# A change to a kernel

A Trainium2 kernel in raw Bass. Each change is traced through the code before it is run; then its result is given, and at the end why.

## The inputs

From the reference program:

~~~python
D_MODEL = 1024
BATCH = 1
SEQ = 512
DEPTH = 1
CTX_LEN = 256
GRID_W = 64
N_MIXERS = 3
CHUNK = 64
Q_BLOCK = 128
EPS = 1e-6
GDN_HEADS = 8
GDN_DK = D_MODEL // GDN_HEADS
GDN_DV = D_MODEL // GDN_HEADS
GDN_CONV = 5
GDN_IN = 2 * GDN_HEADS * GDN_DK + 2 * GDN_HEADS * GDN_DV + 4 * GDN_HEADS
MLSTM_HEADS = 8
MLSTM_DQK = D_MODEL // (2 * MLSTM_HEADS)
MLSTM_DV = D_MODEL // MLSTM_HEADS
MLSTM_IN = 2 * MLSTM_HEADS * MLSTM_DQK + 2 * MLSTM_HEADS * MLSTM_DV + 4 * MLSTM_HEADS
ATTN_HEADS = 8
ATTN_KV_HEADS = 2
ATTN_GROUP = ATTN_HEADS // ATTN_KV_HEADS
ATTN_DH = D_MODEL // ATTN_HEADS
ATTN_IN = (ATTN_HEADS + 2 * ATTN_KV_HEADS) * ATTN_DH
ROPE_THETA = 10000.0
FFN_DIM = ((8 * D_MODEL // 3 + 127) // 128) * 128
FFN_CONV = 3
F32 = jnp.float32
DEPTH_2 = 2
N_EVEN = (DEPTH_2 + 1) // 2
N_ODD = DEPTH_2 // 2
RMS_EPS = 1e-6
A_HEADS = 8
A_KV_HEADS = 2
A_HEAD_DIM = 64
A_WINDOW = 128
B_HEADS = 4
B_KEY_DIM = 64
B_VAL_DIM = 128
B_GATE_RANK = 16
B_GATE_TAU = 16.0
C_HEADS = 8
def setup_inputs(seed=0):
    out = dict(first_inputs(seed))
    for name, value in second_inputs(seed + 1).items():
        if name != "x":
            out[name + "_2"] = value
    return out
def setup_inputs(seed=0):
    import zlib
    import numpy as np
    out = dict(_drawn_inputs(seed))
    spreads = {}
    factors = {'ctx': 3.246,
     'c_ctx': 4.766,
     'norm1_g': 6.202,
     'norm2_g': 5.191,
     'ffn_conv_b': 7.248,
     'gdn_norm_g': 8.0,
     'norm1_w_2': 2.846,
     'a_q_norm_2': 8.0,
     'a_k_norm_2': 8.0,
     'a_sinks_2': 31.256,
     'b_gate_bias_2': 4.977,
     'b_out_norm_2': 4.889,
     'c_q_norm_2': 8.0,
     'c_k_norm_2': 8.0,
     'moe_b_group_2': 6.79,
     'moe_b_expert_2': 8.0}
    for name, (base, spread) in spreads.items():
        noise = np.random.default_rng([zlib.crc32(name.encode()), seed]).standard_normal(out[name].shape)
        drawn = base * np.exp(spread * noise) if base else spread * noise
        out[name] = jnp.asarray(drawn.astype(out[name].dtype))
    for name, factor in factors.items():
        out[name] = (out[name] * factor).astype(out[name].dtype)
    return out
~~~

## The kernel

This version passes the check below. Parts that the changes do not touch are left out, as marked.

~~~python
import math
import numpy as np
import concourse.bass as bass
import concourse.mybir as mybir
F32 = mybir.dt.float32
I32 = mybir.dt.int32
U32 = mybir.dt.uint32
ALU = mybir.AluOpType
ACT = mybir.ActivationFunctionType
AX = mybir.AxisListType
P = 128
D = 1024
KD = D // P
L = 512
LB = L // P
LC = 256
H = 8
EPS = 1e-6
FFN = 2816
KF = FFN // P
# ... lines 21 to 33 left out
MOE_RING = 14
MOE_SLOT = 2048
NEG = -30000.0
LN_EXP = "natural_log_exp_and_others"
RING = 6
# ... lines 39 to 105 left out
class Engine:
    def __init__(self, nc, name):
        self.sem, self.n = nc.alloc_semaphore(f"{name}_own_step"), 0
# ... lines 109 to 112 left out
class Program:
    def __init__(self, nc, ins, out):
# ... lines 115 to 118 left out
        self.w_loaded = [nc.alloc_semaphore(f"w_loaded{i}") for i in range(RING)]
        self.w_done = nc.alloc_semaphore("w_done")
        self.output_stored = nc.alloc_semaphore("output_stored")
        total = 0
# ... lines 123 to 128 left out
        self.total = 53184
        self.arena = nc.alloc_sbuf_tensor("arena", [P, self.total], F32)
        self.bank = [nc.alloc_psum_tensor(f"bank{i}", [P, 512], F32) for i in range(8)]
# ... lines 132 to 137 left out
        self.ring = self.view(r0, RING, D)
        self.r0 = r0
        top = self.total - 2560
        self.norm_r = [self.cols(top, 512), self.cols(top + 512, 512)]
# ... lines 142 to 147 left out
    def cols(self, off, n):
        assert off + n <= self.total
        return self.arena[:, off:off + n]
# ... lines 151 to 156 left out
    def S(self, name, a=0, b=None):
        off, n = SCOL[name]
        return self.cols(self.s0 + off + a, (n if b is None else b) - a)
    def sem(self, name):
        if name not in self.sems:
            self.sems[name] = self.nc.alloc_semaphore(name)
        return self.sems[name]
# ... lines 164 to 171 left out
        for sem in self.past:
            sp.sem_clear(sem)
    def release_past(self):
        for sem in self.past:
            self.nc.release_semaphore(sem)
        self.past = []
    def load_until(self, eng, end, ahead=RING):
# ... lines 179 to 184 left out
    def tile(self, eng, n):
        eng.wait_ge(self.w_loaded[n % RING], 16 * (n // RING + 1))
        return self.ring[:, n % RING, :].rearrange("p (k m) -> p k m", k=KD)
    def project(self, eng, w, dst, src, ready=None):
        for k in range(KD):
            if ready is not None:
                eng.wait_ge(ready, k + 1)
            mm = eng.matmul(dst, w[:, k, :], src[:, k, :], start=(k == 0), stop=(k == KD - 1))
        return mm
# ... lines 194 to 201 left out
    def begin(self):
# ... lines 203 to 206 left out
        c1 = self.S("c1").rearrange("p (k s) -> p k s", k=KD)
        s = {n: self.sem("begin_" + n) for n in ["consts", "smalls", "x", "ctx", "silu", "cond", "kept", "made", "squares", "added",
                                                 "sums", "rstd", "mods"]}
        w0 = TILE0["mod1"]
        jobs = [(self.h, self.x, L, "x", self.norm_r[0]), (self.hc, self.xc, LC, "ctx", self.norm_r[1])]
        with nc.Block() as block:
# ... lines 213 to 242 left out
            def _(dve):
# ... lines 244 to 255 left out
                for i, name in enumerate(["lat", "ctx"]):
                    dve.tensor_tensor(self.mod[name][:, 0:16], mods[:, :, i], self.S("mod_b", 0, 16), ALU.add).then_inc(s["mods"], 1)
# ... lines 258 to 262 left out
            def _(pe):
# ... lines 264 to 271 left out
                for i in range(4):
                    self.row_product(pe, w0 + 4 * i, self.bank[i], cond, range(4))
                    if i == 2:
                        pe.wait_ge(s["consts"], 16)
                        for j, (dst, src, n, *_) in enumerate(jobs):
                            pe.wait_ge(s["added"], (KD - 1) * (j + 1))
                            pe.matmul(self.bank[5 + j][:, 0:n], self.C("ones"), dst[:, 0, :], start=True, stop=True).then_inc(s["sums"], 1)
# ... lines 279 to 281 left out
                fold(3).then_inc(s["made"], 1)
    def norm_stats(self, name, dst):
        nc = self.nc
        sq, ss = self.sem(name + "_squares"), self.sem(name + "_sums")
        r = self.norm_r[0]
        with nc.Block() as block:
# ... lines 288 to 291 left out
            def _(act):
                act.preload_act_table_set(LN_EXP)
                for k in range(KD):
                    act.activation(dst[:, k, :], self.x[:, k, :], ACT.Square).then_inc(sq, 1)
# ... lines 296 to 308 left out
    def gains(self, dve, gain, scale, factor=None):
        g = self.mod["g1"][:, 0:KD]
        self.dve.after(dve, dve.tensor_scalar(g, scale, 1.0, None, ALU.add))
        last = dve.tensor_tensor(g, g, gain, ALU.mult)
# ... lines 313 to 315 left out
    def scale_steps(self, dve, jobs, scaled):
        for dst, src, n, r, *_ in jobs:
            for k in range(KD):
                dve.tensor_tensor(dst[:, k, :], src[:, k, :], r[:, 0:n], ALU.mult).then_inc(scaled, 1)
    def shift_steps(self, act, jobs, scaled, ready):
        for j, (dst, src, n, r, g, shift) in enumerate(jobs):
            for k in range(KD):
                act.wait_ge(scaled, KD * j + k + 1)
                act.activation(dst[:, k, :], dst[:, k, :], ACT.Identity, scale=g[:, k:k + 1], bias=shift[:, k:k + 1]).then_inc(ready, 1)
    def apply(self, name, job):
        nc = self.nc
        scaled, ready = self.sem(name + "_scaled"), self.sem(name + "_ready")
        with nc.Block() as block:
            @block.sync
            def _(sp):
                self.clear_past(sp)
            @block.vector
            def _(dve):
                self.scale_steps(dve, [job], scaled)
            @block.scalar
# ... lines 336 to 341 stand in the diff
        self.hc = self.view(f + KD * L, KD, LC)
        self.vnat = self.view(f, 6, H * P)
        f += KD * (L + LC)
        self.qT = self.view(f, H, L)
        f += H * L
        self.kT = self.view(f, H, L + LC)
        f += H * (L + LC)
        self.vT = self.view(f, H, L + LC)
        self.knat = self.view(f, 6, H * P)
        f += H * (L + LC)
        self.g_free = f
    def gdn_project(self):
        nc = self.nc
        f = self.g_free
        gbuf = [self.cols(f + 1536 + 512 * i, 512) for i in range(2)]
        wba = self.view(f + 2560, KD, 32)
        self.ba = self.view(f + 2560 + 256, 6, 32)
        w0 = TILE0["gdn_in"]
        wba_in, centre, taps = self.sem("wba_loaded"), self.sem("conv_centre"), self.sem("conv_taps")
        silu_done = self.sem("gdn_silu")
        gate_out, ba_done = [self.software_sem(f"gate_stored{i}") for i in range(2)], self.sem("ba_projected")
        scaled, ready = self.sem("norm1_scaled"), self.sem("norm1_ready")
# ... lines 364 to 377 stand in the diff
        with nc.Block() as block:
            @block.sync
            def _(sp):
                sp.dma_start(wba, self.ins["w_ba"].rearrange("p (k m) -> p k m", k=KD)).then_inc(wba_in, 16)
# ... lines 382 to 403 stand in the diff
                    if m < 24:
                        act.wait_ge(taps, m + 1)
                        x = whole(m)
                        act.activation(x, x, ACT.Silu).then_inc(silu_done, 1)
# ... lines 408 to 430 stand in the diff
                            n, s = dst.shape[1], j - 2
                            lo, hi = max(0, -s), n - max(0, s)
                            last = dve.scalar_tensor_tensor(dst[:, lo:hi], b[:, lo + s:hi + s], conv[:, m, j:j + 1],
                                                            dst[:, lo:hi], ALU.mult, ALU.add)
# ... lines 435 to 442 stand in the diff
                    pool.wait_ge(silu_done, 24 + h + 1)
                    pool.dma_start(self.gate_dram[:, h * L:(h + 1) * L], gbuf[h % 2]).then_inc(gate_out[h % 2], 16)
                for i in range(2):
                    pool.wait_ge(gate_out[i], 16 * H // 2)
    def gdn_prepare(self):
        nc = self.nc
        f = self.g_free
# ... lines 450 to 453 left out
        both, turned_rows = self.view(f, 6, 32), self.cols(f + 192, 768)[0:32, :]
# ... lines 455 to 457 left out
        ba = self.ba.rearrange("p c (d w h) -> p c d w h", d=2, w=2)
        squares, sums = self.sem("qk_squares"), self.sem("qk_sums")
        rstd, scaled = self.sem("qk_rstd"), self.sem("qk_scaled")
# ... lines 461 to 464 left out
        def job(j):
# ... lines 466 to 471 left out
        with nc.Block() as block:
# ... lines 473 to 480 left out
            def _(act):
# ... lines 482 to 487 left out
                def rstds(j):
                    act.wait_ge(sums, j + 1)
                    x, parts = job(j)
# ... lines 491 to 497 left out
                    else:
                        act.activation(sq[j % 2][:, 0:n], sq[j % 2][:, 0:n], ACT.Exp, scale=-0.5).then_inc(rstd, 1)
                for j in range(16):
                    x, _ = job(j)
                    if j >= 2:
                        act.wait_ge(scaled, j - 1)
# ... lines 504 to 547 left out
            def _(dve):
# ... lines 549 to 560 left out
                def keep(n):
                    src, dst, c, g = turns[n]
# ... lines 563 to 572 left out
                total = self.bank[7][:, 0:96].rearrange("p (a b) -> p a b", a=6)
# ... lines 574 to 586 left out
    def gdn_core(self):
# ... lines 588 to 592 left out
        S = self.view(f, 2 * H, P)
# ... lines 594 to 606 left out
        c1, c2 = cond[:, 0:16].rearrange("p (k s) -> p k s", k=KD), cond[:, 16:24].rearrange("p (k s) -> p k s", k=KD)
# ... lines 608 to 613 left out
        bank = lambda b: self.bank[b][:, :].rearrange("p (a b) -> p a b", a=4)
        X, Z, Y, M = [bank(0), bank(1)], [bank(2), bank(3)], [bank(4), bank(5)], [bank(6), bank(7)]
        pairs = [(s, g) for s in range(6) for g in range(2)]
# ... lines 617 to 625 left out
        w0 = TILE0["mod2"]
# ... lines 627 to 642 left out
        with nc.Block() as block:
# ... lines 644 to 862 left out
            def _(dve):
                def gate(p, u):
# ... lines 865 to 945 left out
    def gdn_finish(self):
# ... lines 947 to 949 left out
        gate = self.view(f + H * L, H, L)
        gate_in, x_in = self.sem("gate_loaded"), self.sem("x_reloaded")
        w0 = TILE0["gdn_out"]
        square, rstd, total, scale, normed = self.out_norm(
# ... lines 954 to 992 left out
    def out_norm(self, name, jobs, scratch):
# ... lines 994 to 1005 left out
        def total(pe, j):
# ... lines 1007 to 1010 left out
        def scale(dve, j):
            src, dst, gain, factor = jobs[j]
# ... lines 1013 to 1016 left out
    def out_projection(self, pe, w0, src, first=0):
# ... lines 1018 to 1040 left out
    def residual_squares(self, act):
        done, squared, summed = self.sem("residual_added"), self.sem("residual_squared"), self.sem("residual_summed")
        total = self.sem("residual_total")
# ... lines 1044 to 1051 left out
        act.activation(r, r, ACT.Exp, scale=-0.5)
# ... lines 1053 to 1055 left out
    def ffn(self):
# ... lines 1057 to 1064 left out
        N2, K1, J = L // 2, KD // 2, KF // 2
        ht = self.cols(f, 4 * K1 * N2).rearrange("p (t k n) -> p t k n", t=4, k=K1)
        f += 4 * K1 * N2
        ws = [self.cols(f + 2048 * i, 2048) for i in range(2)]
# ... lines 1069 to 1071 left out
        w0, w1 = TILE0["ffn_in"], TILE0["ffn_out"]
        taps = self.S("fconv").rearrange("p (m j) -> p m j", m=KF)
        centre, conv, silus, acts, made, sums, turned, kept, halves = (self.sem("ffn_" + n) for n in [
            "centre", "conv", "silu", "act", "made", "sums", "turned", "kept", "halves"])
        scaled, ready = self.sem("norm2_scaled"), self.sem("norm2_ready")
        added, squared, gains, totals, weights, both = (self.sem("final_" + n) for n in
                                                        ["added", "squared", "gains", "totals", "weights", "both"])
        lat, even = self.mod["lat"], self.mod["even"]
        job = (h, self.x, L, self.norm_r[0], self.mod["g1"], lat[:, 24:32])
        g2, r1, r12, inv, tmp = self.mod["tmp"][:, 0:KD], self.norm_r[0], self.norm_r[1], self.norm_sq[0], self.norm_sq[1]
        left, right = slice(0, N2), slice(N2, L)
# ... lines 1083 to 1087 left out
        def slot_in(eng, n):
            eng.wait_ge(self.w_loaded[n % RING], 16 * (n // RING + 1))
        with nc.Block() as block:
# ... lines 1091 to 1095 left out
            def _(pe):
                for m in range(KF):
                    up, gate = w0 + 2 * m, w0 + 2 * m + 1
                    wu, wg = (self.ring[:, n % RING, :].rearrange("p (k c) -> p k c", k=KD) for n in (up, gate))
                    s4 = ws[m % 2].rearrange("p (t k c) -> p t k c", t=4, k=K1)
# ... lines 1101 to 1127 left out
                for t in range(KF):
                    w, s4 = blocks(w1 + t), ws[t % 2][:, 0:1024].rearrange("p (t c) -> p t c", t=4)
                    slot_in(pe, w1 + t)
                    parts = [((2 * t + jj) // J, (2 * t + jj) % J, slice(jj * P, jj * P + P)) for jj in range(2)]
# ... lines 1132 to 1159 left out
            def _(act):
                self.shift_steps(act, [job], scaled, ready)
                def silu(m):
                    act.wait_ge(conv, m + 1)
                    act.activation(cv[m % 2], cv[m % 2], ACT.Silu).then_inc(silus, 1)
# ... lines 1165 to 1185 left out
            def _(dve):
# ... lines 1187 to 1212 left out
                def input_sums(b11, b12, b21, b22, out, n):
# ... lines 1214 to 1216 left out
                    dve.tensor_tensor(out[2], b22, b12, ALU.subtract).then_inc(halves, 1)
                    dve.wait_ge(halves, n + 2)
                    dve.tensor_tensor(out[3], b21, out[1], ALU.subtract).then_inc(halves, 1)
                def combine(m):
                    dve.wait_ge(made, m + 1)
                    if m >= 2:
                        dve.wait_ge(acts, m - 1)
                    u2, u3 = cv[m % 2][:, left], cv[m % 2][:, right]
                    P1, P2, P3, P4, P5, P6, P7 = (product(m, p) for p in range(1, 8))
                    self.dve.after(dve, dve.tensor_copy(u2, P1))
                    dve.tensor_tensor(a[:, m, left], u2, P2, ALU.add)
                    self.dve.after(dve, dve.tensor_tensor(a[:, m, right], u2, P6, ALU.add))
                    self.dve.after(dve, dve.tensor_tensor(u3, a[:, m, right], P7, ALU.add))
                    dve.tensor_tensor(a[:, m, right], a[:, m, right], P5, ALU.add)
                    dve.tensor_tensor(gated[m % 2][:, left], u3, P4, ALU.add)
                    dve.tensor_tensor(gated[m % 2][:, right], u3, P5, ALU.add).then_inc(turned, 1)
                    dve.wait_ge(turned, m + 1)
                    dve.tensor_tensor(a[:, m, right], a[:, m, right], P3, ALU.add).then_inc(kept, 1)
# ... lines 1235 to 1244 left out
                dve.tensor_tensor(g2, self.S("final_g"), self.S("final_g"), ALU.mult).then_inc(gains, 1)
                in_sums(0)
                dve.wait_ge(ready, KD)
# ... lines 1248 to 1250 left out
                for m in range(KF):
                    combine(m)
                    dve.wait_ge(centre, m + 1)
# ... lines 1254 to 1256 left out
                    dve.scalar_tensor_tensor(x[:, 0:L - 1], b[:, 1:L], taps[:, m, 2:3], x[:, 0:L - 1],
                                             ALU.mult, ALU.add).then_inc(conv, 1)
# ... lines 1259 to 1266 left out
                for t in range(KF):
                    if 2 * t // J != (2 * t + 2) // J:
                        i = 2 * t // J
                        dve.wait_ge(made, KF + i + 1)
                        P1, P2, P3, P4, P5, P6, P7 = (product(i, p) for p in range(1, 8))
# ... lines 1272 to 1279 left out
                        dve.tensor_tensor(u[1], u[0], P7, ALU.add)
                        self.dve.after(dve, dve.tensor_tensor(u[2], u[0], P5, ALU.add))
                        add(0, right, u[2])
                        add(1, left, u[1])
                        self.dve.after(dve, add(1, right, u[1]))
                        add(0, right, P3).then_inc(added, 1)
                        add(1, left, P4)
                        self.dve.after(dve, add(1, right, P5))
                        dve.engine_nop().then_inc(added, 1)
                        dve.engine_nop().then_inc(kept, 1)
                    if t + 2 < KF:
                        out_sums(t + 2)
                self.gains(dve, self.S("norm1_2", 0, 8), even[:, 8:16], self.S("final_g"))
                dve.wait_ge(weights, 1)
                dve.tensor_tensor(tmp, self.bank[1][:, :], inv, ALU.mult).then_inc(both, 1)
# ... lines 1295 to 1305 stand in the diff
                side_sync(sp)
                self.clear_past(sp)
# ... lines 1308 to 1319 stand in the diff
            @block.scalar
            def _(act):
# ... lines 1322 to 1343 stand in the diff
        jobs, scratch = norms if norms is not None else ([], None)
        square, rstd, total, apply, normed = self.out_norm(name, jobs, scratch) if jobs else [None] * 5
        with nc.Block() as block:
            @block.sync
            def _(sp):
                self.load_until(sp, w0 + KD, ahead=0)
            @block.tensor
            def _(pe):
                if jobs:
                    w = self.tile(pe, w0)
# ... lines 1354 to 1359 left out
                    mm.then_inc(self.w_done, 1)
# ... lines 1361 to 1377 left out
    def band_side(self, layer, band, hankel):
        row = self.cols(self.total - BAND_LEN, BAND_LEN)
        made, kept, turned, copied = (self.sem("band_" + n) for n in ["made", "kept", "turned", "copied"])
        stored, spread = self.software_sem("band_stored"), self.software_sem("band_spread")
        flat = [a.rearrange("p a b -> p (a b)") for a in (band, hankel)]
        def tensor(pe, m):
            if m == 0:
                pe.matmul(self.bank[7][0:H, 0:BAND_LEN], self.S("rel")[0:32, :], self.C("bucket")[0:32, :],
                          start=True, stop=True).then_inc(made, 1)
            if m in (2, 3):
                pe.wait_ge(spread, 16 * (layer + 1))
                for i in (2 * m - 4, 2 * m - 3):
                    if i >= 2:
                        pe.wait_ge(copied, i - 1)
                    pe.matmul(self.bank[6 + i % 2][:, :], self.C("flip"), flat[1][:, 512 * i:512 * i + 512],
                              start=True, stop=True).then_inc(turned, 1)
        def vector(dve, m):
            if m == 0:
                dve.wait_ge(made, 1)
# ... lines 1397 to 1408 left out
    def norm_side(self, name, jobs, ones, width, scratch, bank):
        sq, ss, r, nd = (self.sem(name + n) for n in ["_squares", "_sums", "_rstd", "_normed"])
        t = [self.cols(scratch + 512 * i, 512) for i in range(4)]
        def square(act, j):
            if j >= 2:
                act.wait_ge(ss, j - 1)
            act.activation(t[j % 2], jobs[j][0], ACT.Square).then_inc(sq, 1)
        def rstd(act, j):
# ... lines 1417 to 1421 left out
            act.activation(t[2 + j % 2], t[2 + j % 2], ACT.Exp, scale=-0.5).then_inc(r, 1)
        def total(pe, j):
# ... lines 1424 to 1427 left out
        def scale(dve, j):
            dve.wait_ge(r, j + 1)
            dve.scalar_tensor_tensor(jobs[j][0], jobs[j][0], jobs[j][1], t[2 + j % 2], ALU.mult, ALU.mult).then_inc(nd, 1)
        return square, rstd, total, scale, r
    def turn_side(self, name, groups, bank):
        turned, even, odd = self.sem(name + "_turned"), self.sem(name + "_even_kept"), self.sem(name + "_odd_kept")
        def turn(pe, n):
            if n >= 2:
                pe.wait_ge([even, odd][n % 2], (n - 2) // 2 + 1)
# ... lines 1437 to 1439 left out
        def keep_even(act, n):
            if n % 2 == 0:
                act.wait_ge(turned, n + 1)
                act.activation(groups[n][1], self.bank[bank + n % 2][:, :].rearrange("p (a b) -> p a b", a=4), ACT.Copy).then_inc(even, 1)
        def keep_odd(dve, n):
            if n % 2 == 1:
                dve.wait_ge(turned, n + 1)
                dve.tensor_copy(groups[n][1], self.bank[bank + n % 2][:, :].rearrange("p (a b) -> p a b", a=4)).then_inc(odd, 1)
        return turn, keep_even, keep_odd
    def even_mixer(self):
# ... lines 1450 to 1457 left out
        band = self.view(f, H, 2 * P)
        f += 2048
        o = self.view(f, KD, L)
        f += KD * L
        free = f
        vaT, vbT = self.view(free, 1, L), self.view(free + 512, 4, L)
        w0 = TILE0["even_in"]
        dsts = [qa[:, i, :] for i in range(4)] + [ka[:, 0, :], vaT[:, 0, :]] + [qb[:, i, :] for i in range(2)] + \
            [kb[:, i, :] for i in range(2)] + [vbT[:, i, :] for i in range(4)] + [rb[:, i, :] for i in range(4)]
# ... lines 1467 to 1473 stand in the diff
                         self.S("norm2_2", 0, 8), self.mod["even"][:, 32:40],
                         ([(o[:, 4 + i, :], o[:, 4 + i, :], self.S("b_norm"), rb[:, i, :]) for i in range(4)], free))
    def even_side(self, h, qa, ka, qb, kb, va, vb, vaT, vbT, band, free, even, odd):
        la, t, eb = self.view(free + 12480, 4, 256), self.view(free + 12480 + 1024, 4, 256), self.view(free + 12480 + 2048, 2, L)
        ab = self.cols(free + 12480 + 3072, 512)
        wab, self.blast = self.view(free + 2560, KD, 16), self.view(free + 2688, 2, 8)
        kd = self.view(free + 12480, 2, L)
# ... lines 1481 to 1486 left out
        band_tensor, band_vector, band_gpsimd, band_copied = self.band_side(0, band, self.swa_band)
        square, rstd, total, scale, r = self.norm_side(
# ... lines 1489 to 1494 left out
        def tensor(pe, m):
            band_tensor(pe, m)
            if m == 1:
                pe.wait_ge(s["w"], 16)
                for k in range(KD):
                    mm = pe.matmul(self.bank[4][0:16, :], wab[:, k, :], h[:, k, :], start=(k == 0), stop=(k == KD - 1))
                mm.then_inc(s["ab"], 1)
            if m == 4:
                pe.wait_ge(s["abk"], 1)
                pe.wait_ge(band_copied, 4)
                for b in range(4):
                    mm = pe.matmul(xb[b // 2][:, b % 2, :], ab[0:17, b * P:(b + 1) * P], self.S("gate_up")[0:17, :],
                                   start=True, stop=True)
                mm.then_inc(s["x"], 1)
            if m == 7:
                pe.wait_ge(s["la"], 1)
                for c in range(2):
                    for b in range(4):
                        mm = pe.matmul(cum[c][:, b * P:(b + 1) * P], la[:, b, c * P:(c + 1) * P],
                                       self.C("tri64"), start=True, stop=True)
                mm.then_inc(s["b"], 1)
            if 8 <= m < 13:
                total(pe, m - 8)
            if m >= 13:
                if m == 13:
                    pe.wait_ge(r, 5)
                    pe.wait_ge(odd, 3)
                if m == 14:
                    pe.wait_ge(even, 7)
                    pe.wait_ge(odd, 7)
                turn(pe, m - 13)
        def vector(dve, m):
# ... lines 1527 to 1544 left out
            if m == 8:
                dve.wait_ge(s["eb"], 1)
                dve.wait_ge(odd, 4)
                dve.wait_ge(even, 4)
# ... lines 1549 to 1559 left out
            if m == 10:
                dve.wait_ge(s["ed"], 1)
                dve.wait_ge(even, 5)
                dve.wait_ge(odd, 5)
                self.dve.after(dve, dve.tensor_tensor(kd, kd, kb, ALU.mult))
                dve.tensor_tensor(kb, kb, flat2(t), ALU.mult)
            if 8 <= m < 13:
                scale(dve, m - 8)
            if m >= 13:
                keep_odd(dve, m - 13)
        def scalar(act, m):
            if m == 4:
                act.wait_ge(s["abs"], 1)
                self.act.after(act, act.activation(t, t, ACT.Exp, scale=-1.0))
                act.activation(t, t, ACT.Ln, bias=1.0).then_inc(s["ln"], 1)
            if m == 7:
                act.wait_ge(s["b"], 1)
                for c in range(2):
                    act.activation(eb[:, c, :], cum[c][:, :], ACT.Exp)
                for c in range(2):
                    last = act.activation(flat2(t)[:, c, :], cum[c][:, :], ACT.Exp, scale=-1.0)
                last.then_inc(s["eb"], 1)
                act.wait_ge(odd, 2)
                square(act, 0)
            if 8 <= m < 13:
                if m < 12:
                    square(act, m - 7)
                rstd(act, m - 8)
            if m == 9:
                act.wait_ge(s["ld"], 1)
                act.activation(kd, kd, ACT.Exp).then_inc(s["ed"], 1)
            if m >= 13:
                keep_even(act, m - 13)
        return sync, tensor, vector, scalar, band_gpsimd
    def odd_side(self, q, k, vT, v, band, free, even, odd):
        band_tensor, band_vector, band_gpsimd, band_copied = self.band_side(1, band, self.swa_band)
        square, rstd, total, scale, r = self.norm_side(
            "c_qk", [(q[:, i, :], self.S("c_q")) for i in range(H)] + [(k[:, i, :], self.S("c_k")) for i in range(H)], "ones", P, free, 4)
        turn, keep_even, keep_odd = self.turn_side(
            "odd_v", [([vT[:, 4 * g + i, b * P:(b + 1) * P] for i in range(4)],
                       v[:, b, 512 * g:512 * g + 512].rearrange("p (a b) -> p a b", a=4)) for g in range(2) for b in range(4)], 6)
        def sync(sp):
            pass
        def tensor(pe, m):
            band_tensor(pe, m)
            if m >= 8:
                total(pe, m - 8)
            if m == 20:
                pe.wait_ge(band_copied, 4)
                pe.wait_ge(even, 10)
                pe.wait_ge(odd, 10)
            if m >= 20:
                turn(pe, m - 20)
            if m == 23:
                pe.wait_ge(even, 12)
                pe.wait_ge(odd, 12)
                for n in range(4, 8):
                    turn(pe, n)
        def vector(dve, m):
            band_vector(dve, m)
            if m >= 8:
                scale(dve, m - 8)
            if m >= 20:
                keep_odd(dve, m - 20)
            if m == 23:
                for n in range(4, 8):
                    keep_odd(dve, n)
        def scalar(act, m):
            if m >= 7:
                if m <= 22:
                    act.wait_ge(odd, (m - 6) // 2)
                    square(act, m - 7)
            if m >= 8:
                rstd(act, m - 8)
            if m >= 20:
                keep_even(act, m - 20)
            if m == 23:
                for n in range(4, 8):
                    keep_even(act, n)
        return sync, tensor, vector, scalar, band_gpsimd
    def swa(self, qa, ka, va, band, o, free):
        nc = self.nc
        f = free
# ... lines 1643 to 1647 left out
        s = {n: self.sem("swa_" + n) for n in ["s", "lg", "m", "e", "p", "t", "tk", "o", "ok", "band", "pm"]}
# ... lines 1649 to 1651 left out
        with nc.Block() as block:
# ... lines 1653 to 1688 left out
            def _(pool):
                pool.tensor_tensor(self.swa_band, band,
                                   self.C("swa").rearrange("p (a b) -> p a b", a=1).to_broadcast([P, H, 2 * P]),
                                   ALU.add).then_inc(s["band"], 1)
# ... lines 1693 to 1754 left out
    def gla(self, vb, rb, o, free):
# ... lines 1756 to 1764 left out
        with nc.Block() as block:
# ... lines 1766 to 1828 left out
            def _(act):
                act.activation(rb, rb, ACT.Silu)
                for b in range(4):
                    act.wait_ge(s["o"], 2 * b + 2)
                    for half in range(2):
                        last = act.activation(o[:, 4 + half:8:2, b * P:(b + 1) * P], pair(3 + half), ACT.Copy)
                    last.then_inc(s["ok"], 1)
    def odd_mixer(self):
        f = self.free0
        h = self.view(f, KD, L)
        o = h
        q, k, vT = self.view(f + 4096, H, L), self.view(f + 8192, H, L), self.view(f + 12288, H, L)
        v = self.view(f + 16384, 4, H * P)
        band = self.view(f + 20480, H, 2 * P)
        free = f + 20480 + 2048
# ... lines 1844 to 1850 stand in the diff
    def causal(self, q, k, v, band, o, free):
        nc = self.nc
        pb = [self.cols(free + 512 * i, 512) for i in range(3)]
        pT = [self.view(free + 1536 + 512 * i, 4, P) for i in range(2)]
        st = self.view(free + 2560, 4, 8)
        units = [(n, hh) for n in range(4) for hh in range(H)]
        N = len(units)
        s = {n: self.sem("moba_" + n) for n in ["band", "s", "lg", "m", "e", "p", "t", "tk", "o", "ok"]}
        far = self.cols(free + 2600, 8)
        def width(n):
            return (n + 1) * P
        with nc.Block() as block:
            @block.gpsimd
            def _(pool):
                pool.tensor_copy(far, band[:, :, 0])
                pool.tensor_tensor(self.swa_band, band, self.C("causal").rearrange("p (a b) -> p a b", a=1).to_broadcast([P, H, 2 * P]),
                                   ALU.add).then_inc(s["band"], 1)
# ... lines 1868 to 1901 left out
            def _(dve):
# ... lines 1903 to 1909 left out
                def scale(j):
# ... lines 1911 to 1916 left out
                dve.wait_ge(s["band"], 1)
# ... lines 1918 to 1954 left out
    def route(self, layer):
# ... lines 1956 to 1973 left out
        key, place, base, shift, cap, picked = (new(1, 32) for _ in range(6))
# ... lines 1975 to 2064 left out
        def vector_steps(dve):
# ... lines 2066 to 2092 left out
            c2 = counts
# ... lines 2094 to 2169 left out
    def experts(self, layer, gate):
# ... lines 2171 to 2173 left out
        ring = self.view(f + 8192, MOE_RING, MOE_SLOT)
# ... lines 2175 to 2210 left out
        def slot_in(eng, n):
            eng.wait_ge(loaded[n % MOE_RING], 16 * (n // MOE_RING + 1))
            return ring[:, n % MOE_RING, :]
        with nc.Block() as block:
# ... lines 2215 to 2267 left out
            def _(pe):
# ... lines 2269 to 2279 left out
                def hidden(i, quarters):
                    parts = seq[i][2]
# ... lines 2282 to 2303 left out
                def output(i):
                    parts = seq[i][2]
# ... lines 2306 to 2627 left out
def lay_out(i):
# ... lines 2629 to 2655 left out
    taps = lambda w, n: w.T.reshape(n, P, -1).transpose(1, 0, 2).reshape(P, -1)
    sm = {"c1": np.stack([columns(i["c"][0]), columns(i["c_ctx"])], 2).reshape(P, 16),
          "mod_b": np.concatenate([columns(i["b_mod"][0]), columns(i["ada_b_2"])], 1), "norm1_g": columns(i["norm1_g"][0]), "norm2_g": columns(i["norm2_g"][0]),
          "final_g": columns(i["final_norm_g"]), "conv5": taps(i["gdn_conv_w"][0], 24),
# ... lines 2660 to 2692 left out
~~~

## The check

Each version is built for the chip and then run in the instruction-level simulator with its race detector on. The run must end, and the outputs must be finite and agree with the reference within bounds. A version can fail by a data race, a semaphore race, a deadlock, NaN or inf, wrong values, a read of memory that it has not written, or a refusal by the build. The simulator fills memory that was never written with NaN and refuses most reads of bytes that still belong to an earlier tile. The race detector takes semaphore waits and drains, with what follows from them, as order. Queue order serves between TensorE's matmuls and transposes, except in the row-tile case below; on another engine it does not order a compute instruction's write after an earlier compute instruction's read, whatever the distance. It also counts as data races, when nothing orders them, two engines on one PSUM bank and 32-partition quadrant, reads included; two matmuls from different row tiles of one tiling mode into one bank and quadrant; and two Pool instructions in which different Q7 cores both read or both write the same 16 partitions, the cores being counted from each operand's start partition. A wait on an engine's compute instruction covers its earlier compute instructions. Most reads of SBUF or PSUM bytes last written under another tensor's name are refused, padding included.

## Change 1, to the kernel above

~~~diff
--- before.py
+++ after.py
@@ -336,6 +336,103 @@
             def _(act):
                 self.shift_steps(act, [job], scaled, ready)
         self.release_past()
+    def seven(self, name, w0, src, ht, ws, u, dst, free=None):
+        made, sums, halves, taken = (self.sem(name + n) for n in ["_made", "_sums", "_halves", "_taken"])
+        K1, N2 = KD // 2, L // 2
+        left, right = slice(0, N2), slice(N2, L)
+        ht = ht.rearrange("p (t k n) -> p t k n", t=4, k=K1)
+        place = {1: (0, 0), 2: (1, 0), 4: (2, 0), 6: (3, 0), 7: (0, 1), 5: (1, 1), 3: (2, 1)}
+        last_read = {1: 1, 2: 2, 4: 5, 6: 3, 7: 4, 5: 7, 3: 8}
+        P1, P2, P3, P4, P5, P6, P7 = (self.bank[b][:, N2 * h:N2 * h + N2] for b, h in (place[p] for p in range(1, 8)))
+        def slot_in(eng, n):
+            eng.wait_ge(self.w_loaded[n % RING], 16 * (n // RING + 1))
+        def tensor(pe, i, ready=None, side=None):
+            up, gate = w0 + 2 * i, w0 + 2 * i + 1
+            wu, wg = (self.ring[:, n % RING, :].rearrange("p (k c) -> p k c", k=KD) for n in (up, gate))
+            s4 = ws[i % 2].rearrange("p (t k c) -> p t k c", t=4, k=K1)
+            def free_for(p):
+                if i >= 1:
+                    pe.wait_ge(taken, 8 * (i - 1) + last_read[p])
+            def group(out, w, x, ahead=None, count=0):
+                for k in range(K1):
+                    if ahead is not None:
+                        pe.wait_ge(ahead, count + k + 1)
+                    mm = pe.matmul(out, w[:, k, :], x[:, k, :], start=(k == 0), stop=(k == K1 - 1))
+                return mm
+            slot_in(pe, up)
+            free_for(1)
+            group(P1, wu[:, 0:K1, :], src[:, 0:K1, left], ready).then_inc(made, 1)
+            free_for(2)
+            group(P2, wu[:, K1:KD, :], src[:, K1:KD, left], ready, K1).then_inc(made, 1)
+            if side is not None:
+                side(0)
+            slot_in(pe, gate)
+            if i == 0:
+                pe.wait_ge(halves, 4)
+            free_for(4)
+            group(P4, wg[:, K1:KD, :], ht[:, 3, :, :]).then_inc(made, 1)
+            free_for(6)
+            pe.wait_ge(sums, 4 * i + 4)
+            for k in range(K1):
+                mm = pe.matmul(P6, s4[:, 1, k, :], ht[:, 1, k, :], start=(k == 0), stop=(k == K1 - 1))
+                if k < 2:
+                    mm.then_inc(self.w_done, 1)
+            mm.then_inc(made, 1)
+            free_for(7)
+            group(P7, s4[:, 2, :, :], ht[:, 2, :, :]).then_inc(made, 1)
+            if side is not None:
+                side(1)
+            free_for(5)
+            group(P5, s4[:, 0, :, :], ht[:, 0, :, :]).then_inc(made, 1)
+            free_for(3)
+            group(P3, s4[:, 3, :, :], src[:, K1:KD, right]).then_inc(made, 1)
+        def weights(dve, i):
+            for n in (w0 + 2 * i, w0 + 2 * i + 1):
+                slot_in(dve, n)
+            if i >= 2:
+                dve.wait_ge(made, 7 * (i - 1))
+            a, b = self.ring[:, (w0 + 2 * i) % RING, :], self.ring[:, (w0 + 2 * i + 1) % RING, :]
+            out = [ws[i % 2][:, 512 * t:512 * t + 512] for t in range(4)]
+            dve.tensor_tensor(out[0], b[:, 0:512], b[:, 512:1024], ALU.add).then_inc(sums, 1)
+            dve.wait_ge(sums, 4 * i + 1)
+            dve.tensor_tensor(out[1], out[0], a[:, 0:512], ALU.subtract).then_inc(sums, 1)
+            dve.tensor_tensor(out[2], a[:, 0:512], b[:, 0:512], ALU.subtract).then_inc(sums, 1)
+            dve.wait_ge(sums, 4 * i + 2)
+            dve.tensor_tensor(out[3], a[:, 512:1024], out[1], ALU.subtract).then_inc(sums, 1)
+        def inputs(dve):
+            b11, b12, b21, b22 = (src[:, k, n] for k in (slice(0, K1), slice(K1, KD)) for n in (left, right))
+            out = [ht[:, t, :, :] for t in range(4)]
+            dve.tensor_tensor(out[0], b12, b11, ALU.subtract).then_inc(halves, 1)
+            dve.wait_ge(halves, 1)
+            dve.tensor_tensor(out[1], b22, out[0], ALU.subtract).then_inc(halves, 1)
+            dve.tensor_tensor(out[2], b22, b12, ALU.subtract).then_inc(halves, 1)
+            dve.wait_ge(halves, 2)
+            dve.tensor_tensor(out[3], b21, out[1], ALU.subtract).then_inc(halves, 1)
+        def combine(dve, i, side):
+            c1, c2 = dst(i)
+            dve.wait_ge(made, 7 * i + 1)
+            dve.tensor_copy(u[0], P1).then_inc(taken, 1)
+            dve.wait_ge(taken, 8 * i + 1)
+            dve.wait_ge(made, 7 * i + 2)
+            if free is not None:
+                free(dve, i)
+            dve.tensor_tensor(c1[:, left], u[0], P2, ALU.add).then_inc(taken, 1)
+            side(0)
+            dve.wait_ge(made, 7 * i + 4)
+            dve.tensor_tensor(u[1], u[0], P6, ALU.add).then_inc(taken, 1)
+            dve.wait_ge(taken, 8 * i + 3)
+            dve.wait_ge(made, 7 * i + 5)
+            dve.tensor_tensor(u[2], u[1], P7, ALU.add).then_inc(taken, 1)
+            dve.wait_ge(taken, 8 * i + 4)
+            dve.tensor_tensor(c2[:, left], u[2], P4, ALU.add).then_inc(taken, 1)
+            side(1)
+            dve.wait_ge(made, 7 * i + 6)
+            dve.tensor_tensor(c2[:, right], u[2], P5, ALU.add).then_inc(taken, 1)
+            dve.tensor_tensor(u[0], u[1], P5, ALU.add).then_inc(taken, 1)
+            dve.wait_ge(taken, 8 * i + 7)
+            dve.wait_ge(made, 7 * i + 7)
+            dve.tensor_tensor(c1[:, right], u[0], P3, ALU.add).then_inc(taken, 1)
+        return tensor, weights, inputs, combine, taken
     def gdn_layout(self):
         f = self.free0
         self.h = self.view(f, KD, L)
@@ -364,14 +461,21 @@
         jobs = [(self.h, self.x, L, self.norm_r[0], self.mod["g1"], self.mod["lat"][:, 0:8]),
                 (self.hc, self.xc, LC, self.norm_r[1], self.mod["g1c"], self.mod["ctx"][:, 0:8])]
         conv = self.S("conv5").rearrange("p (m j) -> p m j", m=24)
+        u = [self.cols(f + 256 * i, 256) for i in range(3)]
+        ht, ws0, ws1 = self.cols(f + 3008, 4096), self.cols(f + 7104, 2048), self.cols(self.total - 2560 - 2048, 2048)
+        raw = [self.cols(f + 768, 512)] + [self.cols(f + 9152 + 512 * i, 512) for i in range(3)]
+        ctx_made = self.sem("ctx_made")
+        def raw_free(dve, i):
+            if i >= 14:
+                dve.wait_ge(silu_done, 2 * i - 2)
+        tensor, weights, inputs, combine, taken = self.seven(
+            "gdn", w0, self.h, ht, [ws0, ws1], u, lambda i: (raw[2 * (i % 2)], raw[2 * (i % 2) + 1]), raw_free)
         def parts(m):
-            b, c = self.bank[m % 3][:, :], self.bank[3 + m % 3][:, 0:LC]
+            b, c = raw[m % 4], self.bank[4 + m % 3][:, 0:LC]
             if m < 8:
                 return [(self.qT[:, m, :], b)]
-            if m < 24:
-                dst = self.kT[:, m - 8, :] if m < 16 else self.vT[:, m - 16, :]
-                return [(dst[:, 0:LC], c), (dst[:, LC:], b)]
-            return [(gbuf[m % 2], b)]
+            dst = self.kT[:, m - 8, :] if m < 16 else self.vT[:, m - 16, :]
+            return [(dst[:, 0:LC], c), (dst[:, LC:], b)]
         def whole(m):
             return self.qT[:, m, :] if m < 8 else self.kT[:, m - 8, :] if m < 16 else \
                 self.vT[:, m - 16, :] if m < 24 else gbuf[m % 2]
@@ -382,22 +486,23 @@
                 self.load_until(sp, w0 + 32)
             @block.tensor
             def _(pe):
-                for m in range(32):
-                    if m == 8:
+                for i in range(16):
+                    if i == 4:
                         pe.wait_ge(ready, 2 * KD)
                         pe.wait_ge(wba_in, 16)
                         for c in range(6):
                             src = self.hc[:, :, c * P:c * P + P] if c < 2 else self.h[:, :, (c - 2) * P:(c - 1) * P]
                             for k in range(KD):
-                                mm = pe.matmul(self.bank[6][:, c * 32:c * 32 + 32], src[:, k, :], wba[:, k, :],
+                                mm = pe.matmul(self.bank[7][:, c * 32:c * 32 + 32], src[:, k, :], wba[:, k, :],
                                                start=(k == 0), stop=(k == KD - 1))
                         mm.then_inc(ba_done, 1)
-                    w = self.tile(pe, w0 + m)
-                    if m >= 3:
-                        pe.wait_ge(taps if m < 27 else silu_done, m - 2)
-                    if 8 <= m < 24:
-                        self.project(pe, w, self.bank[3 + m % 3][:, 0:LC], self.hc)
-                    self.project(pe, w, self.bank[m % 3][:, :], self.h, ready if m == 0 else None).then_inc(self.w_done, 1)
+                    if 4 <= i < 12:
+                        for m in (2 * i, 2 * i + 1):
+                            w = self.tile(pe, w0 + m)
+                            if m >= 11:
+                                pe.wait_ge(taps, m - 2)
+                            self.project(pe, w, self.bank[4 + m % 3][:, 0:LC], self.hc).then_inc(ctx_made, 1)
+                    tensor(pe, i, ready if i == 0 else None)
             @block.scalar
             def _(act):
                 def silu(m):
@@ -408,23 +513,27 @@
                     else:
                         if m >= 26:
                             act.wait_ge(gate_out[m % 2], 16 * ((m - 24) // 2))
-                        act.activation(gbuf[m % 2], self.bank[m % 3][:, :], ACT.Silu).then_inc(silu_done, 1)
+                        act.activation(gbuf[m % 2], raw[m % 4], ACT.Silu).then_inc(silu_done, 1)
                 self.shift_steps(act, jobs, scaled, ready)
-                for m in range(24):
-                    act.wait_ge(self.w_done, w0 + m + 1)
-                    for dst, b in parts(m):
-                        last = act.activation(dst, b, ACT.Copy, scale=conv[:, m, 2:3])
-                    last.then_inc(centre, 1)
-                    if m >= 1:
-                        silu(m - 1)
+                for i in range(12):
+                    for m in (2 * i, 2 * i + 1):
+                        if m >= 8:
+                            act.wait_ge(ctx_made, m - 7)
+                        act.wait_ge(taken, 8 * i + 8)
+                        for dst, b in parts(m):
+                            last = act.activation(dst, b, ACT.Copy, scale=conv[:, m, 2:3])
+                        last.then_inc(centre, 1)
+                    if i >= 1:
+                        silu(2 * i - 2)
+                        silu(2 * i - 1)
+                silu(22)
                 silu(23)
                 for m in range(24, 32):
-                    act.wait_ge(self.w_done, w0 + m + 1)
+                    act.wait_ge(taken, 8 * (m // 2) + 8)
                     silu(m)
             @block.vector
             def _(dve):
-                self.scale_steps(dve, jobs, scaled)
-                for m in range(24):
+                def filtered(m):
                     dve.wait_ge(centre, m + 1)
                     for j in [0, 1, 3, 4]:
                         for dst, b in parts(m):
@@ -435,8 +544,21 @@
                         if j < 4:
                             self.dve.after(dve, last)
                     last.then_inc(taps, 1)
-                dve.wait_ge(ba_done, 1)
-                dve.tensor_copy(self.ba, self.bank[6][:, 0:192].rearrange("p (c j) -> p c j", c=6))
+                self.scale_steps(dve, jobs[:1], scaled)
+                weights(dve, 0)
+                dve.wait_ge(ready, KD)
+                inputs(dve)
+                self.scale_steps(dve, jobs[1:], scaled)
+                for i in range(16):
+                    def side(n):
+                        if n == 0 and i + 1 < 16:
+                            weights(dve, i + 1)
+                        if 1 <= i <= 12:
+                            filtered(2 * i - 2 + n)
+                    combine(dve, i, side)
+                    if i == 5:
+                        dve.wait_ge(ba_done, 1)
+                        dve.tensor_copy(self.ba, self.bank[7][:, 0:192].rearrange("p (c j) -> p c j", c=6))
             @block.gpsimd
             def _(pool):
                 for h in range(H):
@@ -1295,11 +1417,13 @@
                 dve.wait_ge(weights, 3)
                 dve.tensor_tensor(r12, r12, r1, ALU.mult)
         self.release_past()
-    def project_all(self, name, w0, dsts, src, job, sides, final=None):
+    def project_all(self, name, w0, dsts, src, job, sides, ht, ws, u, final=None):
         nc = self.nc
         even, odd = self.sem(name + "_even_kept"), self.sem(name + "_odd_kept")
         side_sync, side_tensor, side_vector, side_scalar, side_gpsimd = sides(even, odd)
         scaled, ready = self.sem(name + "_scaled"), self.sem(name + "_ready")
+        pairs = len(dsts) // 2
+        tensor, weights, inputs, combine, taken = self.seven(name, w0, src, ht, ws, u, lambda i: (dsts[2 * i], dsts[2 * i + 1]))
         with nc.Block() as block:
             @block.sync
             def _(sp):
@@ -1308,12 +1432,10 @@
                 self.load_until(sp, w0 + len(dsts))
             @block.tensor
             def _(pe):
-                for m in range(len(dsts)):
-                    w = self.tile(pe, w0 + m)
-                    if m >= 4:
-                        pe.wait_ge([even, odd][m % 2], (m - 4) // 2 + 1)
-                    self.project(pe, w, self.bank[m % 4][:, :], src, ready if m == 0 else None).then_inc(self.w_done, 1)
-                    side_tensor(pe, m)
+                for i in range(pairs):
+                    tensor(pe, i, ready if i == 0 else None, (lambda n: side_tensor(pe, 2 * i - 2 + n)) if i else None)
+                for n in range(2):
+                    side_tensor(pe, 2 * pairs - 2 + n)
             @block.gpsimd
             def _(pool):
                 side_gpsimd(pool)
@@ -1322,22 +1444,28 @@
                 act.preload_act_table_set(LN_EXP)
                 self.shift_steps(act, [job], scaled, ready)
                 for m in range(len(dsts)):
-                    if m % 2 == 0:
-                        act.wait_ge(self.w_done, w0 + m + 1)
-                        act.activation(dsts[m], self.bank[m % 4][:, :], ACT.Copy).then_inc(even, 1)
                     side_scalar(act, m)
             @block.vector
             def _(dve):
                 self.scale_steps(dve, [job], scaled)
-                if final is not None:
-                    dve.wait_ge(scaled, KD)
-                    for k in range(KD):
-                        dve.scalar_tensor_tensor(self.x[:, k, :], self.x[:, k, :], final[0][:, k:k + 1], final[1], ALU.mult, ALU.mult)
-                for m in range(len(dsts)):
-                    if m % 2 == 1:
-                        dve.wait_ge(self.w_done, w0 + m + 1)
-                        dve.tensor_copy(dsts[m], self.bank[m % 4][:, :]).then_inc(odd, 1)
-                    side_vector(dve, m)
+                weights(dve, 0)
+                dve.wait_ge(ready, KD)
+                inputs(dve)
+                def side(i, n):
+                    if n == 0 and i + 1 < pairs:
+                        weights(dve, i + 1)
+                    if i >= 1:
+                        side_vector(dve, 2 * i - 2 + n)
+                for i in range(pairs):
+                    combine(dve, i, lambda n: side(i, n))
+                    dve.wait_ge(taken, 8 * i + 8)
+                    dve.engine_nop().then_inc(even, 1)
+                    dve.engine_nop().then_inc(odd, 1)
+                    if i == 0 and final is not None:
+                        for k in range(KD):
+                            dve.scalar_tensor_tensor(self.x[:, k, :], self.x[:, k, :], final[0][:, k:k + 1], final[1], ALU.mult, ALU.mult)
+                for n in range(2):
+                    side_vector(dve, 2 * pairs - 2 + n)
         self.release_past()
     def project_out(self, name, w0, src, gate, gain, scale, norms=None):
         nc = self.nc
@@ -1467,7 +1595,8 @@
         self.swa_band = self.view(free + 4096 + 4096 + 64, H, 2 * P)
         self.project_all("even", w0, dsts, h, (h, self.x, L, self.norm_r[1], self.mod["g1"], self.mod["even"][:, 0:8]),
                          lambda even, odd: self.even_side(h, qa, ka, qb, kb, va, vb, vaT, vbT, band, free, even, odd),
-                         (self.S("final_g"), self.norm_r[0]))
+                         o.rearrange("p a b -> p (a b)"), [self.cols(free + 10304, 2048), self.cols(free + 4864, 2048)],
+                         [self.cols(free + 6912 + 256 * i, 256) for i in range(3)], (self.S("final_g"), self.norm_r[0]))
         self.swa(qa, ka, va, band, o, free + 4096)
         self.gla(vb, rb, o, free)
         self.project_out("even_out", TILE0["even_out"], o, self.mod["even"][:, 16:24],
@@ -1844,7 +1973,9 @@
         self.swa_band = self.view(free + 2624, H, 2 * P)
         self.project_all("odd", TILE0["odd_in"], [a[:, i, :] for a in (q, k, vT) for i in range(H)], h,
                          (h, self.x, L, self.norm_r[0], self.mod["g1"], self.mod["odd"][:, 0:8]),
-                         lambda even, odd: self.odd_side(q, k, vT, v, band, free, even, odd))
+                         lambda even, odd: self.odd_side(q, k, vT, v, band, free, even, odd),
+                         self.cols(free + 4672, 4096), [self.cols(free + 8768 + 2048 * i, 2048) for i in range(2)],
+                         [self.cols(self.total - 1536 + 256 * i, 256) for i in range(3)])
         self.causal(q, k, v, band, o, free)
         self.project_out("odd_out", TILE0["odd_out"], o, self.mod["odd"][:, 16:24],
                          self.S("norm2_2", 8, 16), self.mod["odd"][:, 32:40])
~~~

### Trace

1. Hunks in order.
 - `seven` is new: PSUM banks 0 to 3 in halves of 256 columns; semaphores `_made`, `_sums`, `_halves`, `_taken`; buffers `ht`, `ws`, `u`; the weight ring.
 - `gdn_project` setup: new `u`, `ht`, `ws0`, `ws1`, four `raw` buffers, `ctx_made`; context results move to banks 4 to 6.
 - gdn TensorE: sixteen pairs, with `ba` moved to bank 7.
 - gdn ScalarE: reads `raw`, waits on `taken` and `ctx_made`.
 - gdn VectorE: `weights`, `inputs`, `combine`, `filtered`.
 - `project_all`: takes `ht, ws, u`; VectorE now makes every `even` and `odd` increment; the final gain moves after pair 0.
 - `even_mixer` and `odd_mixer`: pass the new scratch.

2. The algebra of `seven`. `s4[:,0]` is b1+b2 of the gate tile, `s4[:,1]` that minus a1, `s4[:,2]` is a1-b1, `s4[:,3]` is a2 minus `out[1]`. With S1=b1+b2, S2=S1-a1, T1=b12-b11, T2=b22-T1, this is Winograd's form. P6=S2·T2, P7=(a1-b1)(b22-b12), P5=S1·T1, P3=S4·b22, P4=b2·(b21-T2). C1 left is P1+P2. u1=P1+P6, u2=u1+P7, C2 left=u2+P4, C2 right=u2+P5, C1 right=u1+P5+P3. The sign of P4 fits `out[3]` = b21-out[1]. The values are right if the order holds.

3. Counts. `made` rises by 7 per pair in the order P1, P2, P4, P6, P7, P5, P3. `combine` waits 7i+1, +2, +4, +5, +6, +7, which fit; P4 is third and is covered by the wait on five. `taken` rises by 8: copy 1, c1 left 2, u1 3, u2 4, c2 left 5, c2 right 6, u0 7, c1 right 8. `last_read` gives P1:1, P2:2, P6:3, P7:4, P4:5, P5:7, P3:8, which matches each product's own last read.

4. Does protecting each product's own columns also protect its bank? `place` puts P1 at (0,0) and P7 at (0,1), so both are in bank 0, on all 128 partitions. P2 and P5 share bank 1; P4 and P3 share bank 2. The Trainium skill's PSUM page says that a TensorE write and a VectorE read of one bank and quadrant collide even at disjoint columns, and that guarding must be by bank, not address.

5. First trip, gdn, i=0. VectorE runs `dve.wait_ge(made, 7 * i + 1)` and `dve.tensor_copy(u[0], P1)`, reading bank 0 once made is 1. TensorE then issues P2, waits `halves` 4, issues P4, waits `sums` 4, issues P6, then `free_for(7)`. With i=0 `free_for` does nothing, so P7 writes bank 0.
 What could order the copy before P7? `halves` 4 and `sums` 4 both come from `inputs` and `weights(0)`, which VectorE issues before the copy. `slot_in` waits only on weight DMAs. TensorE has no `side` in gdn. Could P7 precede the copy instead? The copy waits only for made 1, P1's increment. So neither order is enforced: TensorE may write bank 0 while VectorE reads it.

6. Middle trip, i=5. P7 waits `taken` 8*4+4=36. The read of P1 of this pair is increment 41. `sums` 24 comes from `weights(5)`, issued in `side(0)` of combine 4. Again the P1 read and the P7 write are open. In the other direction, P1 of pair 6 waits taken 41, while P7 of pair 5 is read by increment 44; both are in bank 0. Bank 1 has P5 (waiting taken 39) against P2's read, increment 42. Bank 2 has P3 (waiting taken 40) against P4's read, increment 45. The conflict recurs on every trip.

7. The last trip, i=15, has P3 waiting taken 120 while P4's read is 125, both in bank 2. The same holds. Within TensorE the `start` of P7 clears bank 0's bits, but P1's group is complete by then, and queue order serves between those matmuls, so the sums themselves are not damaged by the flags.

8. Reuse of `u` on VectorE. In gdn the last instruction of combine(i) is `dve.tensor_tensor(c1[:, right], u[0], P3, ALU.add)`, a read of `u[0]` with increment 8i+8. The next combine begins with `tensor_copy(u[0], P1)`, a write, after only `made` 7(i+1)+1. P1 of pair i+1 on TensorE waits taken 8i+1, not 8i+8. Under the check's rule queue order does not put a VectorE write after an earlier read, so pair 0 against pair 1 is a write-after-read race. In `project_all` the printed `dve.wait_ge(taken, 8 * i + 8)` closes this one. Inside a trip, rewriting `u[0]` at increment 7 follows a wait on taken 8i+4, which covers its earlier readers.

9. `raw` and the context banks. Pair i writes `raw[2*(i%2)]` and the next; `parts(m)` uses `raw[m % 4]`, which agrees for m=2i and 2i+1. At pair 2, `filtered(0)` and `filtered(1)` last read slots 0 and 1. Those calls fall in combine 1, and pair 2 then rewrites them; combine 2 first waits for taken 17, a later VectorE increment, and, as a wait on an engine's instruction covers earlier ones, it closes that. ScalarE's centre read is closed by `centre` inside `filtered`. From i=14, `silu_done` 2i-2 = 26 covers m=24 and 25, right for the gate readers. Context bank m=11 reuses bank 6, last used at m=8, with taps 9; that is correct.

10. Deadlock. `weights(i+1)` in `side(0)` needs tiles 2i+2 and 2i+3; with six slots these can load before pair i frees its own two. PE of pair i waits only for `weights(i)`, made in combine i-1, and for earlier `taken` values. In the even layer 18 outputs give 9 pairs; `side_tensor(13)` runs in pair 7, and `even` 7 at m=14 is met after pair 6, before combine 8. In the odd layer m=23 waits 12, met after pair 11. No cycle appears in the printed lines.

11. Space and initialisation. In gdn, offsets from f are u 0–768, raw0 768–1280, gbuf 1536–2560, wba 2560–2816, ba 2816–3008, ht 3008–7104, ws0 7104–9152, raw 9152–10688: no overlap. ws1 ends at total-2560, where `norm_r` starts. In even, ws takes free+4864–6912 and 10304–12352, with u at 6912–7680 and `swa_band` at 8256–10304: disjoint. Where free0 and the ring lie is left out. Each buffer is written before its first read. VectorE takes at most one PSUM input per instruction, so operands are legal.

12. Ranking. The bank 0 conflict in the first gdn pair is unordered by any printed wait and recurs in each pair and in all three projections; the `u[0]` reuse in gdn is a second unordered access, met at pair 1. No build refusal or hang is found that comes before them. The forecast is that the run is reported as a data race, first on bank 0 between P7's matmul and the read of P1.

Verdict before the run: it fails with a data race (chance of passing: 4 in 100).

### Result

The version failed with a data race.

~~~text
PsumBankConflict: PSUM bank conflict (core 0): PE WRITE(bank0) and the earlier DVE READ(bank0) both use PSUM bank 0, partitions 0-31, and nothing orders them: the earlier instruction is DVE instruction #47 and engine PE is only synchronized with DVE instructions through #38.
Prior Instruction I-1385 : DVE TensorCopy wait:S[gdn_made]>=1 out=[dt.float32@arena_set+37522:[[53184, 128], [1, 256]]] in=[dt.float32@bank0_set:[[512, 128], [1, 256]]]  update:S[gdn_taken]++1
Current Instruction I-378 :  PE Matmult out=[dt.float32@bank0_set+256:[[512, 128], [1, 256]]] in=[dt.float32@arena_set+42578:[[53184, 128], [1, 256]], dt.float32@arena_set+45650:[[53184, 128], [1, 128]]] start_tensor_calc=True stop_tensor_calc=False tile_size=(128, 128) tile_position=(0, 0) 
~~~

## Trying a fix

Step 5 found it: I-1385 reads P1 (VectorE #47), I-378 writes P7, and TensorE has synchronized only through #38. Guards must follow bank partners, in steps 6 and 7 too. Also mended: step 8's `u[0]`, the context wait on `taps`, and the first ScalarE square in `odd_side`.

~~~diff
--- before.py
+++ after.py
@@ -343,5 +343,5 @@
         ht = ht.rearrange("p (t k n) -> p t k n", t=4, k=K1)
         place = {1: (0, 0), 2: (1, 0), 4: (2, 0), 6: (3, 0), 7: (0, 1), 5: (1, 1), 3: (2, 1)}
-        last_read = {1: 1, 2: 2, 4: 5, 6: 3, 7: 4, 5: 7, 3: 8}
+        last_read = {1: -4, 2: -1, 4: 0, 6: -5, 7: 1, 5: 2, 3: 5}
         P1, P2, P3, P4, P5, P6, P7 = (self.bank[b][:, N2 * h:N2 * h + N2] for b, h in (place[p] for p in range(1, 8)))
         def slot_in(eng, n):
@@ -352,6 +352,6 @@
             s4 = ws[i % 2].rearrange("p (t k c) -> p t k c", t=4, k=K1)
             def free_for(p):
-                if i >= 1:
-                    pe.wait_ge(taken, 8 * (i - 1) + last_read[p])
+                if 8 * i + last_read[p] > 0:
+                    pe.wait_ge(taken, 8 * i + last_read[p])
             def group(out, w, x, ahead=None, count=0):
                 for k in range(K1):
@@ -411,4 +411,6 @@
         def combine(dve, i, side):
             c1, c2 = dst(i)
+            if i >= 1:
+                dve.wait_ge(taken, 8 * i)
             dve.wait_ge(made, 7 * i + 1)
             dve.tensor_copy(u[0], P1).then_inc(taken, 1)
@@ -497,11 +499,12 @@
                                                start=(k == 0), stop=(k == KD - 1))
                         mm.then_inc(ba_done, 1)
-                    if 4 <= i < 12:
-                        for m in (2 * i, 2 * i + 1):
-                            w = self.tile(pe, w0 + m)
-                            if m >= 11:
-                                pe.wait_ge(taps, m - 2)
-                            self.project(pe, w, self.bank[4 + m % 3][:, 0:LC], self.hc).then_inc(ctx_made, 1)
-                    tensor(pe, i, ready if i == 0 else None)
+                    def context(n):
+                        if n == 0 and 4 <= i < 12:
+                            for m in (2 * i, 2 * i + 1):
+                                w = self.tile(pe, w0 + m)
+                                if m >= 11:
+                                    pe.wait_ge(taps, m - 2)
+                                self.project(pe, w, self.bank[4 + m % 3][:, 0:LC], self.hc).then_inc(ctx_made, 1)
+                    tensor(pe, i, ready if i == 0 else None, context)
             @block.scalar
             def _(act):
@@ -1757,5 +1760,5 @@
             if m >= 7:
                 if m <= 22:
-                    act.wait_ge(odd, (m - 6) // 2)
+                    act.wait_ge(odd, (m - 5) // 2)
                     square(act, m - 7)
             if m >= 8:
~~~

Each second product now waits for its partner's read, and the next pair's first for the second's last. Pair 5's context m=11 waited for `taps` 9, from `filtered(8)` behind that pair's P2: a deadlock, so context follows P2, before `w_done`. ScalarE's square at m=7 waited for `odd` 0 although VectorE now writes `q`; it waits for 1. The waits add no cycle in printed code; left-out side lines are the remaining risk. Chance of passing: 77 in 100.

The patched version passed the check.

The run confirms that the five edits together pass; none was tested alone, so the context move, the `u[0]` wait and `odd_side`'s `(m - 5) // 2` are not separately proven, and the patched version was not run on a chip. The patch cures the fault. It gives up P7, P5 and P3 running ahead of their bank partners' reads, the next pair's P1, P2 and P4 running ahead of the reads of P7, P5 and P3, and context running ahead of P1 and P2, for m=2i and pair 4 too, though only m=2i+1 from pair 5 on closed the cycle.

## Why change 1 failed

The deciding rule is the checker's and that of the Trainium skill's PSUM page: order accesses by bank and quadrant. Before the change each projection had its own whole bank, refilled only after a wait on `even`, `odd`, `taps` or `silu_done`.

The chip could be harmed: that page reports PSUM_COLLISION and mostly wrong data in the colliding read when the two overlap in time (not run).

The trace in hindsight. The forecast was right. Steps 4 and 5 decided it, naming the pair in the message.

Step 10 is false: "No cycle appears in the printed lines." It lists what TensorE waits for and leaves out `taps`; step 9 counted that wait but not its place. Step 12's sentence on hangs stands, since this one comes at pair 5, after both accesses that it ranks. But "The conflict recurs on every trip" in step 6, with "The same holds" in step 7 and "recurs in each pair" in step 12, is false for gdn, where TensorE never gets past this wait to issue pair 5. The deadlock itself was not run.

Step 8's `u[0]` race is real by the code; the patched version adds `dve.wait_ge(taken, 8 * i)`. No step followed what the removal of ScalarE's own copies left unordered in `odd_side`: `square(act, 0)` at m=7 read `q` behind a wait for 0. The failing run settles only the bank doubt.

To carry over. When two products share a PSUM bank and quadrant by columns, let waits order each product's write against another engine's reads of either product, one way or the other, first trip included. When work is deferred into a later trip, check that the engine feeding that trip does not wait for the deferred work first. When a write moves to another engine, recount the waits of its readers.
